# A change to a kernel

A Trainium2 kernel in Tile for eight cores. Each change is traced through the code before it is run; then its result is given, and at the end why.

## The inputs

From the reference program:

~~~python
D_MODEL = 1024
BATCH = 1
SEQ = 256
DEPTH = 2
GRID_W = 64
CTX_LEN = 256
EPS = 1e-6
N_HEADS = 8
Q_LORA = 384
KV_LORA = 256
QK_NOPE = 64
QK_ROPE = 32
V_HEAD = 64
ROPE_BASE = 10000.0
Q_BLOCK = 128
ATTN_SCALE = (QK_NOPE + QK_ROPE) ** -0.5
HY_WIDTH = 512
HY_EMB = 17
HY_FILTER_HIDDEN = 64
HY_DECAY_MIN = -math.log(1e-2) / 1.5
HY_DECAY_MAX = -math.log(1e-2) / 0.3
D_FF = 2816
N_EXPERTS = 8
TOP_K = 2
N_DENSE = (DEPTH + 1) // 2
N_MOE = DEPTH // 2
KV_START = Q_LORA
HY_START = KV_START + KV_LORA + QK_ROPE
GATE_START = HY_START + 3 * HY_WIDTH
IN_COLS = GATE_START + 2 * D_MODEL
kernel_name = 'hybrid_mla_hyena_moe_dit_trunk'
~~~

The reference program's inputs, by name, type and shape, before any split over the cores:

~~~text
x: bfloat16 [1, 256, 1024]
c: bfloat16 [1, 1024]
ctx: bfloat16 [1, 256, 1024]
c_ctx: bfloat16 [1024]
w_mod: bfloat16 [2, 1024, 6144]
b_mod: bfloat16 [2, 6144]
norm1_g: bfloat16 [2, 1024]
norm2_g: bfloat16 [2, 1024]
w_in: bfloat16 [2, 1024, 4256]
q_norm_g: bfloat16 [2, 384]
kv_norm_g: bfloat16 [2, 256]
w_uq: bfloat16 [2, 384, 768]
w_uk: bfloat16 [2, 256, 512]
w_uv: bfloat16 [2, 256, 512]
hy_short_w: bfloat16 [2, 3, 1536]
hy_short_b: bfloat16 [2, 1536]
hy_w1: bfloat16 [2, 17, 64]
hy_b1: bfloat16 [2, 64]
hy_w2: bfloat16 [2, 64, 64]
hy_b2: bfloat16 [2, 64]
hy_w3: bfloat16 [2, 64, 1024]
hy_freq: bfloat16 [2, 64]
hy_decay: bfloat16 [2, 2, 512]
hy_bias: bfloat16 [2, 512]
w_br_attn: bfloat16 [2, 512, 1024]
w_br_hy: bfloat16 [2, 512, 1024]
w_out: bfloat16 [2, 1024, 1024]
ffn_w_gate: bfloat16 [1, 1024, 2816]
ffn_w_up: bfloat16 [1, 1024, 2816]
ffn_w_down: bfloat16 [1, 2816, 1024]
moe_router: bfloat16 [1, 1024, 8]
moe_w_gate: bfloat16 [1, 8, 1024, 2816]
moe_w_up: bfloat16 [1, 8, 1024, 2816]
moe_w_down: bfloat16 [1, 8, 2816, 1024]
final_g: bfloat16 [1024]
~~~

## The kernel

This version passes the check below. Parts that the changes do not touch are left out, as marked.

~~~python
import math
import numpy as np
import concourse.bass as bass
from concourse import mybir
BF = mybir.dt.bfloat16
F16 = mybir.dt.float16
F32 = mybir.dt.float32
U32 = mybir.dt.uint32
ACT = mybir.ActivationFunctionType
ALU = mybir.AluOpType
AX = mybir.AxisListType
CORES = ("core_a", "core_b", "hbm")
GROUPS = [list(range(8))]
EPS = 1e-6
D = 1024
def input_shard_spec():
    return {
        "x": (None, CORES, None),
        "ctx": (None, CORES, None),
        "w_mod": (None, None, CORES),
        "b_mod": (None, CORES),
        "w_uq": (None, None, CORES),
# ... lines 23 to 33 left out
def _tables():
# ... lines 35 to 58 left out
    col = np.tile(np.arange(64, dtype=f32), 4)
# ... lines 60 to 98 left out
    h[0, 768:800] = 1
    t["pk16"] = np.ascontiguousarray(h[:, 128:576])
    t["ident"] = np.eye(128, dtype=np.float16)
    t["iota"] = np.tile(np.arange(256, dtype=f32)[None, :], (128, 1))
    t["eye8"] = np.eye(8, dtype=f32)
    return t
def kernel(tc, ins, outs):
    nc = tc.nc
    T = {k: nc.inline_tensor(v, name="tab_" + k) for k, v in _tables().items()}
    spid = nc.sync.partition_id()
    V, S, G, PE = nc.vector, nc.scalar, nc.gpsimd, nc.tensor
# ... lines 110 to 112 left out
    with stack:
        P = stack.enter_context(tc.sbuf_pool(name="p1", bufs=1))
        P2 = stack.enter_context(tc.sbuf_pool(name="p2", bufs=2))
        PS = stack.enter_context(tc.psum_pool(name="psmm", bufs=6))
        PT = stack.enter_context(tc.psum_pool(name="pstr", bufs=2))
        def sb(name, shape, dt=F32, tag=None, pool=P):
            return pool.tile(shape, dt, name=name, tag=tag or name)
        def mm_ps(name, shape=(128, 512)):
            return PS.tile(list(shape), F32, name=name, tag="mm")
        def tr_ps(name, shape, dt=F16):
            return PT.tile(list(shape), dt, name=name, tag="tr")
        adma = nc.scalar.dma_start
        hold = [None]
        def after(ins):
            hold[0] = ins.ins
        flight = []
        def dma(out, in_, slow=1, room=2.5):
            d = nc.sync.dma_start(out=out, in_=in_)
            sync = mybir.DependencyInfo(mybir.DependencyClass.Sync, mybir.DependencyReason.DATA)
            if hold[0] is not None:
                tc.add_manual_dep(d.ins, hold[0].name, sync, reason="bulk load behind the exchange")
            t = 0.0
            for i_, c_ in reversed(flight):
                if t >= room:
                    tc.add_manual_dep(d.ins, i_.name, sync, reason="few loads in flight")
                    break
                t += c_
            size = math.prod(out.shape) * (4 if out.dtype == F32 else 2)
            flight.append((d.ins, size * slow / 330e3))
            return d
        warm = sb("warm", [1, 8], F32)
        V.memset(warm[:], 0.0)
        S.activation(warm[:, 0:1], warm[:, 1:2], ACT.Silu)
        def table(func, ins):
            with tc.issue_after(ins.ins):
                S.activation(warm[:, 2:3], warm[:, 1:2], func)
        gdma = nc.gpsimd.dma_start
        rows = sb("rows", [64, 128], BF)
        rowb = sb("rowb", [32, 128], BF)
        cc_in = sb("cc_in", [128, 2, 8], BF)
        adma(out=cc_in[:, 0, :], in_=ins["c"].rearrange("o (p k) -> p (o k)", k=8))
        adma(out=cc_in[:, 1, :], in_=ins["c_ctx"].rearrange("(p k) -> p k", k=8))
        wmods, wlats, whgs, wuqs, wuks, wuvs, wbrs, wouts = {}, {}, {}, {}, {}, {}, {}, {}
        def load_wmod(l):
            wmods[l] = sb("wmod%d" % l, [128, 8, 768], BF, tag="wmod")
            wv = ins["w_mod"][l].rearrange("(p k) n -> p k n", k=8)
            return [lambda kk=kk: dma(out=wmods[l][:, kk:kk + 2, :], in_=wv[:, kk:kk + 2, :]) for kk in range(0, 8, 2)]
        for f in load_wmod(0):
            f()
        id16 = sb("id16", [128, 128], F16)
        adma(out=id16[:], in_=T["ident"][:, :])
        adma(out=rows[0:12, :], in_=ins["b_mod"].rearrange("l (i n) -> (l i) n", n=128))
        adma(out=rows[12:28, :], in_=ins["norm1_g"].rearrange("l (k p) -> (l k) p", p=128))
        for i, nm in enumerate(("hy_b1", "hy_b2", "hy_freq")):
            gdma(out=rows[28 + i:29 + i, :], in_=ins[nm].rearrange("(o l) k -> o (l k)", o=1))
        hw1 = sb("hw1", [17, 2, 64], BF)
        adma(out=hw1[:], in_=ins["hy_w1"].rearrange("l k n -> k l n"))
        zf = sb("zf", [17, 256], F32)
        adma(out=zf[:], in_=T["zfeat"][:, :])
        hw2 = sb("hw2", [128, 64], BF)
        adma(out=hw2[:], in_=ins["hy_w2"].rearrange("l k n -> (l k) n"))
        x2 = sb("x2", [128, 512])
        x2b = sb("x2b", [128, 512], BF, tag="tB")
        for s, nm in ((0, "x"), (1, "ctx")):
            for h in range(2):
                gdma(out=x2b[h * 64 + s * 32:h * 64 + s * 32 + 32, :],
                     in_=ins[nm][0][:, h * 512:(h + 1) * 512])
        gdma(out=rowb[0:16, :], in_=ins["norm2_g"].rearrange("l (k p) -> (l k) p", p=128))
        gdma(out=rowb[16:22, :], in_=ins["q_norm_g"].rearrange("l (k p) -> (l k) p", p=128))
        gdma(out=rowb[22:26, :], in_=ins["kv_norm_g"].rearrange("l (k p) -> (l k) p", p=128))
        ident = id16[:]
        k32 = sb("k32", [128, 264], F32)
        def load_win(l):
            wv = ins["w_in"][l].rearrange("(k p) n -> p k n", p=128)
            wl = sb("wlat%d" % l, [128, 8, 672], BF, tag="wlat")
            wlats[l] = wl
            return [lambda kk=kk: dma(out=wl[:, kk:kk + 2, :], in_=wv[:, kk:kk + 2, 0:672]) for kk in range(0, 8, 2)]
        def load_whg(l):
            wv = ins["w_in"][l].rearrange("(k p) n -> p k n", p=128)
            wh = sb("whg%d" % l, [128, 8, 448], BF, tag="whg")
            whgs[l] = wh
            return ([lambda g=g: dma(out=wh[:, :, g * 64:(g + 1) * 64],
                                     in_=wv[:, :, ds(spid * 64 + 672 + g * 512, 64)], slow=2) for g in range(3)]
                    + [lambda g=g: dma(out=wh[:, :, 192 + g * 128:192 + (g + 1) * 128],
                                       in_=wv[:, :, ds(spid * 128 + 2208 + g * 1024, 128)], slow=2) for g in (1, 0)])
        def load_attn(l):
            a = sb("wuqr%d" % l, [128, 3, 96], BF, tag="wuqr")
            dma(out=a[:], in_=ins["w_uq"][l].rearrange("(k p) n -> p k n", p=128))
            b = sb("wukvr%d" % l, [128, 2, 2, 64], BF, tag="wukvr")
            dma(out=b[:, 0], in_=ins["w_uk"][l].rearrange("(k p) n -> p k n", p=128))
            dma(out=b[:, 1], in_=ins["w_uv"][l].rearrange("(k p) n -> p k n", p=128))
            wuqs[l], wuks[l] = a, b
        def load_out(l):
            wb = sb("wbr%d" % l, [128, 8, 128], BF, tag="wbr")
            dma(out=wb[0:64], in_=ins["w_br_attn"][l].rearrange("(r p) n -> p r n", p=64), slow=2)
            dma(out=wb[64:128], in_=ins["w_br_hy"][l].rearrange("(r p) n -> p r n", p=64), slow=2)
            wbrs[l] = wb
            wo = sb("wout%d" % l, [128, 8, 1024], BF, tag="wout")
            wv = ins["w_out"][l].rearrange("(k p) n -> p k n", p=128)
            wouts[l] = wo
            return [lambda kk=kk: dma(out=wo[:, kk:kk + 1, :], in_=wv[:, kk:kk + 1, :]) for kk in range(8)]
        dma(out=k32[:], in_=T["pk32"][:, :])
        hw3 = sb("hw3", [128, 2, 64], BF)
# ... lines 216 to 218 left out
        for l in range(2):
            dma(out=hw3[l * 64:(l + 1) * 64], in_=ins["hy_w3"][l].rearrange("k (f c) -> k f c", f=2)[:, :, ds(spid * 64, 64)])
            dma(out=hdec[:, l], in_=ins["hy_decay"][l][:, ds(spid * 64, 64)].partition_broadcast(128))
        dftm = sb("dftm", [128, 2, 512], F16)
        wl0 = load_win(0)
        wl0[0]()
        wl0[1]()
        krow = sb("krow", [128, 64], F32)
        def load_mixer_small():
            dma(out=krow[64:128, :], in_=T["krow"][:, :, :].rearrange("c a b -> (c a) b")[ds(spid * 64, 64), :])
            for l in range(2):
                dma(out=hbias[:, l], in_=ins["hy_bias"][l][ds(spid * 64, 64)].partition_broadcast(128))
            dma(out=hsw[0:6], in_=ins["hy_short_w"].rearrange("l j (g c) -> (l j) g c", g=3)[:, :, ds(spid * 64, 64)])
            dma(out=hsw[6:8], in_=ins["hy_short_b"].rearrange("l (g c) -> l g c", g=3)[:, :, ds(spid * 64, 64)])
            dma(out=dftm[:], in_=T["dft"][:, :, :])
        k16 = sb("k16", [128, 448], F16)
        idftm = sb("idftm", [128, 4, 256], F16)
        ropeq = sb("ropeq", [128, 256], F32)
        fg = sb("fg", [128, 8, 704], BF, tag="ffnw")
        fgv = ins["ffn_w_gate"][0].rearrange("(k p) n -> p k n", p=128)
        fuv = ins["ffn_w_up"][0].rearrange("(k p) n -> p k n", p=128)
        fd = sb("fd", [128, 3, 1024], BF, tag="ffnd")
        iota = sb("iota", [128, 256], F32)
        selc = sb("selc", [128, 8], F32)
        rtr = sb("rtr", [128, 8, 8], BF)
        fing = sb("fing", [128, 256], BF)
        def load_hyena_consts():
            dma(out=idftm[:], in_=T["idft"][:, :, :])
        def load_ffn():
            for kk in range(0, 8, 4):
                dma(out=fg[:, kk:kk + 4, 0:352], in_=fgv[:, kk:kk + 4, :])
                dma(out=fg[:, kk:kk + 4, 352:704], in_=fuv[:, kk:kk + 4, :])
        def load_ffn_down():
            for i in range(2):
                dma(out=fd[:, i, :], in_=ins["ffn_w_down"][0][i * 128:(i + 1) * 128, :])
            dma(out=fd[0:96, 2, :], in_=ins["ffn_w_down"][0][256:352, :])
        def load_moe_small():
            dma(out=iota[:], in_=T["iota"][:, :])
            dma(out=selc[:], in_=T["eye8"][:, :].rearrange("a b -> (a b)")[ds(spid * 8, 8)].partition_broadcast(128))
            dma(out=rtr[:], in_=ins["moe_router"][0].rearrange("(k p) e -> p k e", p=128))
            for q in range(4):
                dma(out=fing[q * 32:(q + 1) * 32, :], in_=ins["final_g"][q * 256:(q + 1) * 256].partition_broadcast(32))
        moe_q = []
        def moe_load(n):
            for _ in range(n):
                if moe_q:
                    moe_q.pop(0)()
        prm = sb("prm", [128, 31], F32)
        prb = sb("prb", [128, 26], F32)
        pst = tr_ps("prm_ps", [128, 72], BF)
        ident_b = sb("ident_b", [128, 128], BF)
        V.tensor_copy(ident_b[:], ident)
        PE.transpose(pst[:, 0:31], rows[0:31, :], ident_b[0:31, 0:31])
        V.tensor_copy(prm[:], pst[:, 0:31])
        silc = sb("silc", [128, 8, 2], F16)
        S.activation(silc[:].rearrange("p k s -> p s k"), cc_in[:], ACT.Silu)
        def late_params():
            psb = tr_ps("prb_ps", [128, 72], BF)
            PE.transpose(psb[:, 0:26], rowb[0:26, :], ident_b[0:26, 0:26])
            V.tensor_copy(prb[:], psb[:, 0:26])
        def n1g(l):
            return prm[:, 12 + l * 8:20 + l * 8]
        def n2g(l):
            return prb[:, l * 8:(l + 1) * 8]
        cw_vx = sb("cw_vx", [128, 8], F32)
        cw_x0 = sb("cw_x0", [64, 8], F32)
        def conv_params():
            pst = tr_ps("cw_ps", [128, 16], BF)
            PE.transpose(pst[:, 0:8], hsw[:].rearrange("a g c -> a (g c)")[:, 0:128], ident_b[0:8, 0:8])
            PE.transpose(pst[0:64, 8:16], hsw[:].rearrange("a g c -> a (g c)")[:, 128:192], ident_b[0:8, 0:8])
            V.tensor_copy(cw_vx[:], pst[:, 0:8])
            V.tensor_copy(cw_x0[:], pst[0:64, 8:16])
        modt, grow = {}, {}
        def send(cc, sem, out, in_, pattern, sizes=None, kind="repeat"):
            return cc.remote_dma_broadcast_einops(out, in_, remote_sem=sem, sizes=sizes, **{kind: pattern})
        def mod_cols(l):
            ps = mm_ps("ad_ps", (128, 6, 2))
            mine = sb("admine%d" % l, [128, 6, 2], F32)
            for i in range(6):
                for k in range(8):
                    PE.matmul(ps[:, i, :], lhsT=wmods[l][:, k, i * 128:(i + 1) * 128], rhs=silc[:, k, :],
                              start=(k == 0), stop=(k == 7))
            last = V.tensor_tensor(mine[:], ps[:], prm[:, l * 6:l * 6 + 6].unsqueeze(2).to_broadcast([128, 6, 2]), ALU.add)
            ev = sb("adall%d" % l, [128, 8, 12], F32)
            return mine[:].rearrange("p a b -> p (a b)"), ev, last
        def mod_use(l, ev):
            evb = ev[:].rearrange("p r (i s) -> p (r i) s", s=2)
            for part in range(2):
                A = sb("moda%d%d" % (l, part), [128, 8, 2], F32)
                g = n1g(l) if part == 0 else n2g(l)
                b0 = part * 24
                V.scalar_tensor_tensor(A[:], evb[:, b0 + 8:b0 + 16, :], 1.0,
                                       g.unsqueeze(2).to_broadcast([128, 8, 2]), ALU.add, ALU.mult)
                modt[l, part] = (A, evb[:, b0:b0 + 8, :].unsqueeze(2))
            return evb
        def mod_gates(l, evb):
            res = []
            n = 2 if l == 0 else 1
            for i in range(2):
                gb = sb("gb", [128, 8, n, 32], F16, tag="gb")
                src = evb[:, 16 + 24 * i:24 + 24 * i, 0:n]
                V.tensor_scalar(gb[:], src.unsqueeze(3).to_broadcast([128, 8, n, 32]), 0.5 if i == 0 else 1.0, None, ALU.mult)
                gp = mm_ps("grow_ps")
                w = 512 if l == 0 else 256
                for k in range(8):
                    q, kk = (k // 4, k % 4) if l == 0 else (k // 2, k % 2)
                    m = n * 32
                    PE.matmul(gp[q * m:(q + 1) * m, kk * 128:(kk + 1) * 128], lhsT=gb[:, k].rearrange("p s t -> p (s t)"),
                              rhs=ident, start=True, stop=True, tile_position=(0, q * m))
                gt = sb("grow%d_%d" % (l, i), [128, w], F16, tag="g%s%d" % ("rs"[l], i))
                S.activation(gt[:], gp[:, 0:w], ACT.Copy)
                res.append(gt)
            grow[l] = res
        def allgather(out, in_, pattern, sizes=None):
            with tc.collective(replica_groups=GROUPS, shared_outs=[out], sems=1) as cc:
                (recv,) = cc.sems
                inc = cc.remote_dma_broadcast_einops(out, in_, remote_sem=recv, repeat=pattern, sizes=sizes)
                cc.wait_inc(recv, inc, acquire=[out])
        def alltoall(out, in_, pattern, sizes=None):
            with tc.collective(replica_groups=GROUPS, shared_outs=[out], sems=1) as cc:
                (recv,) = cc.sems
                inc = cc.remote_dma_broadcast_einops(out, in_, remote_sem=recv, rearrange=pattern, sizes=sizes)
                cc.wait_inc(recv, inc, acquire=[out])
# ... lines 342 to 347 left out
        def sin_of(fb, src_ps, b, fr, nm):
            MAG = 12582912.0
            a = fb[:, 0:256]
            V.tensor_scalar(a, src_ps, b, fr, ALU.add, ALU.mult)
            n_ = fb[:, 256:512]
            V.tensor_scalar(n_, a, 1.0 / (2 * math.pi), MAG, ALU.mult, ALU.add)
            V.tensor_scalar(n_, n_, MAG, 2 * math.pi, ALU.subtract, ALU.mult)
            V.tensor_tensor(a, a, n_, ALU.subtract)
            V.tensor_scalar(a, a, math.pi, -math.pi, ALU.min, ALU.max)
            o = fb[:, 512 + 256 * nm:768 + 256 * nm]
            return o, S.activation(o, a, ACT.Sin)
        def hyena_filters():
            fb = sb("fb", [128, 2048], F32, tag="agB")
            V.tensor_copy(hw1f[:], hw1[:].rearrange("p l n -> p (l n)"))
            for l in range(2):
                V.tensor_copy(hw2f[l * 64:(l + 1) * 64, l * 64:(l + 1) * 64], hw2[l * 64:(l + 1) * 64, :])
            ps = mm_ps("f1", (128, 256))
            PE.matmul(ps[:], lhsT=hw1f[:], rhs=zf[:], start=True, stop=True)
            h1, _ = sin_of(fb, ps[:], prm[:, 28:29], prm[:, 30:31], 0)
            ps = mm_ps("f2", (128, 256))
            PE.matmul(ps[:], lhsT=hw2f[:], rhs=h1, start=True, stop=True)
            h2, sin2 = sin_of(fb, ps[:], prm[:, 29:30], prm[:, 30:31], 1)
            w3 = fb[:, 1024:1152]
            V.tensor_copy(w3, hw3[:].rearrange("p a b -> p (a b)"))
            dabs = fb[:, 512:768].rearrange("p (l n) -> p l n", l=2)
            kf = fb[:, 1152:1664]
            kk = kf.rearrange("p (l i n) -> p l i n", l=2, i=2)
            with tc.issue_after(sin2.ins):
                S.activation(dabs, hdec[:].rearrange("p l a b -> p l (a b)"), ACT.Abs)
                for i in range(2):
                    S.activation(kk[:, :, i, :], dabs, ACT.Exp, scale=k32[:, 259 + i:260 + i])
            return fb, h2, w3, kf, kk
        def hyena_spectra(fb, h2, w3, kf, kk):
            for l in range(2):
                ps = mm_ps("f3", (128, 256))
                for i in range(2):
                    PE.matmul(ps[:, i * 128:(i + 1) * 128], lhsT=h2[l * 64:(l + 1) * 64, i * 128:(i + 1) * 128],
                              rhs=w3[l * 64:(l + 1) * 64, :], start=True, stop=True)
                V.tensor_tensor(kk[:, l], kk[:, l], ps[:].rearrange("p (i n) -> p i n", i=2), ALU.mult)
            V.memset(kk[0:1, :, 0, 64:128], 0.0)
            ka = fb[:, 0:256].bitcast(F16)
            S.activation(ka, kf, ACT.Abs)
            kav = ka.rearrange("p (l i n) -> p l i n", l=2, i=2)
            ps = mm_ps("f4", (128, 2, 128))
            for i in range(2):
                PE.matmul(ps[:], lhsT=ones16[:], rhs=kav[:, :, i, :], start=(i == 0), stop=(i == 1))
            rn1 = fb[:, 1664:1920].rearrange("p (l f c) -> p l f c", l=2, f=2)
            rn = fb[:, 1920:2048].rearrange("p (l c) -> p l c", l=2)
            V.tensor_copy(rn1, ps[:].rearrange("p l (f c) -> p l f c", f=2))
            V.tensor_tensor(rn, rn1[:, :, 0], rn1[:, :, 1], ALU.add)
            V.reciprocal(rn, rn)
            k4 = kf.rearrange("p (l m c) -> p l m c", l=2, m=4)
            V.tensor_tensor(k4, k4, rn.unsqueeze(2).to_broadcast([128, 2, 4, 64]), ALU.mult)
            sd = sb("sd", [128, 2, 2, 2, 64], F16)
            kv = kf.rearrange("p (l i f c) -> p (l i) f c", l=2, i=2, f=2)
            for q, op in enumerate((ALU.add, ALU.subtract)):
                V.tensor_tensor(sd[:, q].rearrange("p l i c -> p (l i) c"), kv[:, :, 0, :], kv[:, :, 1, :], op)
            ps = mm_ps("f5", (128, 4, 2, 64))
            for ft in range(4):
                for i in range(2):
                    PE.matmul(ps[:, ft], lhsT=dftm[:, i, ft * 128:(ft + 1) * 128],
                              rhs=sd[:, 0 if ft < 2 else 1, :, i, :], start=(i == 0), stop=(i == 1))
            pn = mm_ps("f6", (1, 2, 64))
            for i in range(2):
                PE.matmul(pn[:], lhsT=dftm[:, i, 256:257], rhs=sd[:, 0, :, i, :], start=(i == 0), stop=(i == 1))
            p1 = sb("fp1", [128, 2, 2, 64], F32)
            p2 = sb("fp2", [128, 2, 2, 64], F32)
            p4 = sb("fp4", [128, 2, 2, 64], F32)
            V.tensor_tensor(p1[:], ps[:, 0:2], hbias[:].unsqueeze(1).to_broadcast([128, 2, 2, 64]), ALU.add)
            V.tensor_copy(p2[:], ps[:, 2:4])
            V.memset(p2[0:1, 0], 0.0)
            G.tensor_copy(p4[:], p1[:])
            V.tensor_tensor(p4[0:1, 0], pn[:], hbias[0:1], ALU.add)
            for l in range(2):
                filt[l] = (p1[:, :, l, :], p2[:, :, l, :], p4[:, :, l, :])
        I32 = mybir.dt.int32
        def rsqrt4(src, eps, nm):
            w = sb("rq" + nm, [128, 8], F32, tag="rq", pool=P2)
            x, x4, y, t, z, t2, z2 = (w[:, i:i + 1] for i in range(7))
            V.tensor_scalar(x, src, eps, None, ALU.add)
            V.tensor_scalar(x4, src, eps, 0.25, ALU.add, ALU.mult)
            V.tensor_scalar(y.bitcast(I32), x.bitcast(I32), -0.5, float(0x5F3759DF), ALU.mult, ALU.add)
            V.scalar_tensor_tensor(t, y, x, y, ALU.mult, ALU.mult)
            V.scalar_tensor_tensor(z, t, -3.0, y, ALU.add, ALU.mult)
            V.scalar_tensor_tensor(t2, z, x4, z, ALU.mult, ALU.mult)
            V.scalar_tensor_tensor(z2, t2, -3.0, z, ALU.add, ALU.mult)
            return z2
        def row_rstd(xt, width, pair, nm):
            junk = sb("junk", [128, 512], BF, tag="tA")
            ss = sb("ss" + nm, [128, 1], F32)
            S.activation(junk[:, 0:width], xt, ACT.Square, accum_out=ss[:])
            ps = mm_ps("ss_ps", (128, 1))
            PE.matmul(ps[:], lhsT=pair, rhs=ss[:], start=True, stop=True)
            return rsqrt4(ps[:], D * EPS, nm)
        def norm_pre(nm):
            r = row_rstd(x2[:], 512, k32[:, 0:128], nm)
            xn = sb("xn", [128, 512], F16, tag="xn")
            V.tensor_scalar(xn[:], x2[:], r, 8.0, ALU.mult, ALU.mult)
            pt = tr_ps("xnT", [128, 4, 128])
            for j in range(4):
                PE.transpose(pt[:, j, :], xn[:, j * 128:(j + 1) * 128], ident)
            return pt
        def norm_T(l, part, pt):
            A, ev = modt[l, part]
            hl = sb("hl", [128, 8, 64], F16, tag="hl")
            ptv = pt[:].rearrange("c j (h s t) -> c h j s t", h=2, s=2)
            tmp = sb("hltmp", [128, 8, 2, 32], F32, tag="tB")
            fin = []
            for h in range(2):
                hs_ = slice(h * 4, (h + 1) * 4)
                V.tensor_tensor(tmp[:, hs_], ptv[:, h], A[:, hs_].unsqueeze(3).to_broadcast([128, 4, 2, 32]), ALU.mult)
                fin.append(V.tensor_tensor(hl[:, hs_].rearrange("p k (s t) -> p k s t", s=2), tmp[:, hs_],
                                           ev[:, hs_, 0, :].unsqueeze(3).to_broadcast([128, 4, 2, 32]), ALU.add))
            return hl, fin
        attw = {}
        def attn_weights(l):
            wq = sb("wqx%d" % l, [128, 3, 128], F16, tag="wqx")
            for j in range(3):
                g = prb[:, 16 + l * 3 + j:17 + l * 3 + j]
                V.tensor_scalar(wq[:, j, 0:96], wuqs[l][:, j, :], g, None, ALU.mult)
            V.tensor_copy(wq[:, :, 96:112], wq[:, :, 80:96])
            V.tensor_copy(wq[:, :, 112:128], wq[:, :, 64:80])
            wkv = sb("wkv%d" % l, [128, 2, 2, 64], F16, tag="wkv")
            for j in range(2):
                g = prb[:, 22 + l * 2 + j:23 + l * 2 + j]
                V.tensor_scalar(wkv[:, :, j, :], wuks[l][:, :, j, :], g, None, ALU.mult)
            attw[l] = (wq, wkv)
        def mixer(l, w, pt):
            nq = 2 if l == 0 else 1
            TW = 64 if l == 0 else 32
            NT = 8 * TW
            W = nq * 256
            hT = sb("hT%d" % l, [128, 8, 8, TW], F16, tag="agA")
            LT = sb("LT%d" % l, [128, 8, 384], F16, tag="agL")
            hl, fin = norm_T(l, 0, pt)
            src = hl
            if l == 1:
                src = sb("hl1", [128, 8, 32], F16)
                fin[1] = S.activation(src[:], hl[:, :, 0:32], ACT.Copy)
            cc_ = tc.collective(replica_groups=GROUPS, shared_outs=[hT[:], LT[:]], sems=2)
            cc = cc_.__enter__()
            inc = send(cc, cc.sems[0], hT[:].rearrange("p r k t -> p r (k t)"),
                       src[:].rearrange("p k t -> p (k t)"), "R p f -> S p R f")
            w["hT"](fin[1])
            cc.wait_inc(cc.sems[0], inc, acquire=[hT[:]])
            lat = mm_ps("lat", (128, 384))
            for k in range(8):
# ... lines 495 to 503 left out
            t1 = sb("kr1", [128, 32], F32, tag="kr1")
            t2 = sb("kr2", [128, 32], F32, tag="kr2")
            V.tensor_tensor(t1[64:128], lat[64:128, 256:288], krow[64:128, 0:32], ALU.mult)
            V.tensor_tensor(t2[64:128, 0:16], lat[64:128, 272:288], krow[64:128, 32:48], ALU.mult)
            V.tensor_tensor(t2[64:128, 16:32], lat[64:128, 256:272], krow[64:128, 48:64], ALU.mult)
            G.memset(st[64:128, 256:320], 0.0)
            V.tensor_tensor(st[64:128, 320:384].rearrange("p (a b) -> p a b", a=2),
# ... lines 511 to 520 left out
            inc = send(cc, cc.sems[1], LT[:], lt[:], "R p f -> S p R f")
            cc.wait_inc(cc.sems[1], inc, acquire=[LT[:]])
            cc_.__exit__(None, None, None)
            w["LT"](lti)
            wh = whgs[l]
            hTv = hT[:].rearrange("p r k (s t) -> p k s r t", t=32)
            def proj(c0, m):
                ps = mm_ps("proj")
                for k in range(8):
                    PE.matmul(ps[0:m, 0:W], lhsT=wh[:, k, c0:c0 + m], rhs=hTv[:, k],
                              start=(k == 0), stop=(k == 7))
                return ps
# ... lines 533 to 545 left out
            OC = sb("OC%d" % l, [128, 8, W], F16, tag="agB")
# ... lines 547 to 568 left out
            YY = sb("YY", [128, 4, 2, 64], F16, tag="YY")
            ta = sb("ya", [128, 2, 2, 64], F32, tag="ya")
            tb = sb("yb", [128, 2, 2, 64], F32, tag="yb")
            tc_ = sb("yc", [128, 2, 2, 64], F32, tag="tA")
            td = sb("yd", [128, 2, 2, 64], F32, tag="sg")
            def bc(p_):
                return p_.unsqueeze(2).to_broadcast([128, 2, nq, 64])
# ... lines 576 to 615 left out
                dg = sb("dg", [128, 128], F16, tag="dg", pool=P2)
# ... lines 617 to 648 left out
            cc_.__exit__(None, None, None)
            w["att"](oi)
            w["gates"]()
            mT = sb("mT%d" % l, [128, 8, TW], F16, tag="mT")
            m1 = sb("m1", [128, 512], F32, tag="tA")
            m2 = sb("m2", [128, 512], F32, tag="tB")
            mR = sb("mR%d" % l, [128, 8, TW], F16, tag="mR")
            ph = mm_ps("ph")
            pa = mm_ps("pa")
# ... lines 658 to 660 left out
            for s in range(nq):
# ... lines 662 to 665 left out
                mi = V.tensor_tensor(mT[:, :, s * 32:(s + 1) * 32], m1[:, sl].rearrange("p (r t) -> p r t", r=8),
                                     m2[:, sl].rearrange("p (r t) -> p r t", r=8), ALU.add)
            alltoall(mR[:], mT[:], "R p S f -> S p R f")
            w["mR"](mi)
            mix = mm_ps("mix")
            ncol = 512 if l == 0 else 256
            for k in range(8):
                for h in range(1024 // ncol):
                    PE.matmul(mix[h * TW:(h + 1) * TW, 0:ncol], lhsT=mR[:, k, :],
                              rhs=wouts[l][:, k, h * ncol:(h + 1) * ncol], start=(k == 0), stop=(k == 7),
                              tile_position=(0, h * TW))
            xr = x2 if l == 0 else x1
            tmp = sb("rtmp", [128, 512], F32, tag="tA")
            V.tensor_tensor(tmp[:, 0:ncol], mix[:, 0:ncol], grow[l][0][:], ALU.mult)
            V.tensor_tensor(xr[:], xr[:], tmp[:, 0:ncol], ALU.add)
        x1 = sb("x1", [128, 256], F32)
        wgv = ins["moe_w_gate"][0, 0].rearrange("(k p) n -> p k n", p=128)
# ... lines 683 to 687 left out
        def queue_group(t_):
            g = nxt[0]
            nxt[0] += 1
            wgu[g] = t_
            for a, wv in ((0, wgv), (1, wuv_)):
                for kk in (0, 4):
                    moe_q.append(lambda a=a, wv=wv, kk=kk: dma(
                        out=t_[:, a, kk:kk + 4], in_=wv[:, kk:kk + 4, g * 256:(g + 1) * 256]))
        def queue_down(t_, n):
            for i in range(n):
                f = nxt[1]
                if f >= 22:
                    return
                nxt[1] += 1
                wdt[f] = t_[:, i * 1024:(i + 1) * 1024]
                moe_q.append(lambda f=f: dma(out=wdt[f], in_=wdv[:, f, :]))
        def gview(ap):
            return ap.rearrange("p (a k n) -> p a k n", a=2, k=8)
        for g in range(4):
            queue_group(gview(sb("wgu%d" % g, [128, 4096], BF)[:]))
        mine, ev, last = mod_cols(0)
        V.tensor_copy(x2[:], x2b[:])
        pt0 = norm_pre("n10")
        fparts = hyena_filters()
        allgather(ev[:], mine, "R p f -> S p R f")
        late_params()
        evb0 = mod_use(0, ev)
        after(last)
        wl0[2]()
        wl0[3]()
        load_mixer_small()
        wh0 = load_whg(0)
        for f in wh0[0:3]:
            f()
        def l0_hT(i_):
            after(i_)
            for f in wh0[3:5]:
                f()
            load_attn(0)
            load_hyena_consts()
            dma(out=k16[:], in_=T["pk16"][:, :])
            dma(out=ropeq[:], in_=T["ropeq"][:, :])
        def l0_LT(i_):
            after(i_)
            wo0.extend(load_out(0))
            for f in load_win(1):
                f()
            moe_load(4)
            conv_params()
            hyena_spectra(*fparts)
            with tc.issue_after(i_.ins):
                attn_weights(0)
        wo0 = []
        def l0_hy(i_):
            after(i_)
            for f in wo0[0:4]:
                f()
            moe_load(2)
        def l0_att(i_):
            after(i_)
            for f in wo0[4:8]:
                f()
        def l0_mR(i_):
            after(i_)
            load_ffn()
            load_ffn_down()
            for f in load_wmod(1):
                f()
        mixer(0, dict(hT=l0_hT, LT=l0_LT, conv=lambda: None, hy=l0_hy, att=l0_att, mR=l0_mR, gates=lambda: mod_gates(0, evb0)), pt0)
        hl, fin = norm_T(0, 1, norm_pre("n20"))
        h2T = sb("h2T", [128, 8, 8, 64], F16, tag="agA")
        with tc.collective(replica_groups=GROUPS, shared_outs=[h2T[:]], sems=2) as cc:
            for hh in range(2):
                inc = send(cc, cc.sems[hh], h2T[:, :, hh * 4:hh * 4 + 4, :].rearrange("p r k t -> p r (k t)"),
                           hl[:, hh * 4:hh * 4 + 4, :].rearrange("p k t -> p (k t)"), "R p f -> S p R f")
                cc.wait_inc(cc.sems[hh], inc, acquire=[h2T[:, :, hh * 4:hh * 4 + 4, :]])
        after(fin[1])
        for f in load_whg(1):
            f()
        load_attn(1)
        wo1 = load_out(1)
        for f in wo1:
            f()
        load_moe_small()
        moe_load(100)
        act = sb("fact", [128, 3, 4, 8, 16], BF, tag="th")
        for ft in range(3):
            m = 128 if ft < 2 else 96
            pg = mm_ps("pg")
            pu = mm_ps("pu")
            for kh in range(2):
                for o_, ps in ((0, pg), (352, pu)):
                    for k in range(kh * 4, kh * 4 + 4):
                        PE.matmul(ps[0:m], lhsT=fg[:, k, o_ + ft * 128:o_ + ft * 128 + m], rhs=h2T[:, :, k, :],
                                  start=(k == 0), stop=(k == 7))
            sg = sb("sg", [128, 512], F32, tag="sg")
            si = S.activation(sg[0:m], pg[0:m], ACT.Silu)
            acti = V.tensor_tensor(act[0:m, ft].rearrange("p i r t -> p r i t"),
                            sg[0:m].rearrange("p (r i t) -> p r i t", r=8, i=4),
# ... lines 787 to 789 left out
        YR = sb("YR", [128, 4, 2, 512], BF, tag="agC")
# ... lines 791 to 793 left out
        for h in range(2):
            for i in range(4):
                ps = mm_ps("dn")
                for ft in range(3):
                    m = 128 if ft < 2 else 96
                    PE.matmul(ps[:], lhsT=act[0:m, ft, i].rearrange("p r t -> p (r t)"), rhs=fd[0:m, ft, h * 512:(h + 1) * 512],
                              start=(ft == 0), stop=(ft == 2))
                if i % 2 == 0:
                    yi = V.tensor_copy(y0[:, i, h, :], ps[:])
                else:
                    S.activation(y0[:, i, h, :], ps[:], ACT.Copy)
            inc = send(cc, cc.sems[h], YR[:, :, h, :], y0[:, :, h, :], "R (S p) i n -> S (R p) i n", sizes=dict(i=4),
                       kind="rearrange")
            cc.wait_inc(cc.sems[h], inc, acquire=[YR[:, :, h, :]])
        cc_.__exit__(None, None, None)
        after(yi)
        mine, ev1, last = mod_cols(1)
        allgather(ev1[:], mine, "R p f -> S p R f")
        with tc.issue_after(yi.ins):
            attn_weights(1)
        for h in range(2):
            for i in range(4):
                PE.matmul(fo[h * 64:(h + 1) * 64, :], lhsT=k16[:, i * 64:64 + i * 64], rhs=YR[:, i, h, :],
                          start=(i == 0), stop=(i == 3), tile_position=(0, h * 64))
        tmp = sb("rtmp", [128, 512], F32, tag="tA")
        V.tensor_tensor(tmp[:], fo[:], grow[0][1][:], ALU.mult)
        V.tensor_tensor(x2[:], x2[:], tmp[:], ALU.add)
        pt1 = norm_pre("n11")
        evb1 = mod_use(1, ev1)
        tw = sb("wgu4", [128, 6144], BF, tag="wmod")
        queue_group(gview(tw[:, 0:4096]))
# ... lines 825 to 829 left out
        def l1_hT(i_):
            after(i_)
            moe_load(4)
        def l1_LT(i_):
            after(i_)
            t_ = sb("wd_wlat", [128, 5120], BF, tag="wlat")
            queue_group(gview(t_[:, 0:4096]))
            queue_down(t_[:, 4096:5120], 1)
            moe_load(8)
        def l1_hy(i_):
            after(i_)
            moe_load(6)
            for q in range(4):
                h = q // 2
                V.tensor_copy(x1[q * 32:(q + 1) * 32, :], x2[h * 64:h * 64 + 32, (q % 2) * 256:(q % 2 + 1) * 256])
        def l1_att(i_):
            after(i_)
            queue_group(gview(sb("wgu7", [128, 4096], BF, tag="agA")[:]))
            queue_group(gview(sb("wgu9", [128, 4096], BF, tag="y0")[:]))
            queue_down(sb("wd_whg", [128, 3072], BF, tag="whg")[:], 3)
            moe_load(6)
        def l1_mR(i_):
            after(i_)
            moe_load(8)
        mixer(1, dict(hT=l1_hT, LT=l1_LT, conv=lambda: None, hy=l1_hy, att=l1_att, mR=l1_mR, gates=lambda: mod_gates(1, evb1)), pt1)
        queue_group(gview(sb("wgu8", [128, 4096], BF, tag="agC")[:]))
        queue_down(sb("wd_agL", [128, 3072], BF, tag="agL")[:], 3)
        queue_group(gview(sb("wgu10", [128, 4096], BF, tag="agB")[:]))
        queue_down(sb("wd_out", [128, 8192], BF, tag="wout")[:], 8)
        queue_down(sb("wd_th", [128, 2048], BF, tag="th")[:], 2)
        XA = sb("XA", [128, 2, 1024], F16, tag="mr4")
        CM = sb("CM", [128, 2, 8], F32)
        r = row_rstd(x1[:], 256, k32[:, 128:256], "n21")
        xn = sb("xn1", [128, 256], F16)
        xi = V.tensor_scalar(xn[:], x1[:], r, 8.0, ALU.mult, ALU.mult)
        cc_ = tc.collective(replica_groups=GROUPS, shared_outs=[XA[:], CM[:]], sems=2)
        cc = cc_.__enter__()
        inc = 0
        for q in range(4):
            inc += send(cc, cc.sems[0], XA[:, :, q * 256:(q + 1) * 256], xn[q * 32:(q + 1) * 32, :],
                        "R (i p) n -> S (R p) i n", sizes=dict(i=2))
        cc.wait_inc(cc.sems[0], inc, acquire=[XA[:]])
        after(xi)
        moe_load(4)
        A2, ev2 = modt[1, 1]
        pt = tr_ps("xn1T", [128, 2, 128])
        for j in range(2):
            PE.transpose(pt[:, j, :], xn[:, j * 128:(j + 1) * 128], ident)
        hl2 = sb("hl2", [128, 4, 2, 32], F16)
        ta = sb("hl2t", [128, 4, 2, 32], F32, tag="tB")
        ptv = pt[:].rearrange("c j (q t) -> c q j t", q=4)
        av = A2[:, :, 0].rearrange("p (q j) -> p q j", j=2)
        bv = ev2[:, :, 0, 0].rearrange("p (q j) -> p q j", j=2)
        V.tensor_tensor(ta[:], ptv, av.unsqueeze(3).to_broadcast([128, 4, 2, 32]), ALU.mult)
        V.tensor_tensor(hl2[:], ta[:], bv.unsqueeze(3).to_broadcast([128, 4, 2, 32]), ALU.add)
        lg = mm_ps("lg", (32, 8))
# ... lines 886 to 905 left out
        cmi = V.tensor_tensor(cm[:], cmb[:, 0], cmb[:, 1], ALU.add)
        inc = send(cc, cc.sems[1], CM[:], cm[:], "R (i p) e -> S (R p) i e", sizes=dict(i=2))
        cc.wait_inc(cc.sems[1], inc, acquire=[CM[:]])
        cc_.__exit__(None, None, None)
        after(cmi)
        moe_load(100)
        CMs = sb("CMs", [128, 2, 8], F32)
        V.tensor_tensor(CMs[:], CM[:], selc[:].unsqueeze(1).to_broadcast([128, 2, 8]), ALU.mult)
# ... lines 914 to 919 left out
        pos = mm_ps("pos", (128, 2))
        PE.matmul(pos[:, 0:1], lhsT=k16[:, 320:448], rhs=msk[:, 0:1], start=True, stop=True)
        PE.matmul(pos[:, 1:2], lhsT=k16[:, 320:448], rhs=msk[:, 1:2], start=True, stop=False)
        PE.matmul(pos[:, 1:2], lhsT=ones16[:], rhs=msk[:, 0:1], start=False, stop=True)
        poss = sb("poss", [128, 2], F32)
        V.tensor_copy(poss[:], pos[:, 0:2])
        cnt = sb("cnt", [1, 1], mybir.dt.int32)
        yo = [sb("yo0", [128, 2, 512], BF, tag="idftm"), sb("yo1", [128, 2, 512], BF, tag="x2")]
        def moe_hidden(s0, n, nm):
            oh = sb("oh", [128, 2, 96], F16, tag="oh")
            ohw = sb("ohw", [128, 2, 96], F16, tag="ohw")
# ... lines 931 to 974 left out
        def moe_sum(fo, MRh, h):
            for q in (2 * h, 2 * h + 1):
                for i in range(2):
                    PE.matmul(fo[q * 32:(q + 1) * 32, :], lhsT=k16[:, 256 + i * 32:288 + i * 32],
                              rhs=MRh[:, i, (q % 2) * 256:(q % 2 + 1) * 256], start=(i == 0), stop=(i == 1), tile_position=(0, q * 32))
        ohT0, ma0 = moe_hidden(0, 96, "a")
# ... lines 981 to 986 left out
        ET = mybir.EngineType
        cval = nc.values_load(cnt[0:1, 0:1], min_val=0, max_val=256)
        MR = [sb("MR0", [128, 2, 512], BF, tag="tA"), sb("MR1", [128, 2, 512], BF, tag="sg")]
        cc_ = tc.collective(replica_groups=GROUPS, shared_outs=[MR[0][:], MR[1][:]], sems=2)
        cc = cc_.__enter__()
        for h in range(2):
            moe_down(ohT0, ma0, 96, h)
            inc = send(cc, cc.sems[h], MR[h][:], yo[h][:], "R (S p) i n -> S (R p) i n", sizes=dict(i=2), kind="rearrange")
            cc.wait_inc(cc.sems[h], inc, acquire=[MR[h][:]])
        cc_.__exit__(None, None, None)
        with tc.If(cval > 96):
            for s0 in (96, 176):
# ... lines 999 to 1014 left out
                ohT = sb("ohTb", [128, 2, 128], F16, tag="ohTb")
                pt = tr_ps("ohTp2", [128, 2, 128])
                for i in range(2):
                    PE.transpose(pt[0:n, i, :], ohw[:, i, :], ident)
                V.tensor_copy(ohT[0:n], pt[0:n])
                mb = sb("mactb", [128, 22, 80], F16, tag="mactb")
                for g in range(11):
# ... lines 1022 to 1024 left out
                    sg = sb("msg2", [80, 256], F32, tag="msg", pool=P2)
                    S.activation(sg[:], pg[:, 0, :], ACT.Silu)
                    at = sb("mat", [80, 256], F16, tag="mat")
                    V.tensor_tensor(at[:], sg[:], pg[:, 1, :], ALU.mult)
                    pt = tr_ps("matT", [128, 2, 80])
                    for f in range(2):
                        PE.transpose(pt[:, f, :], at[:, f * 128:(f + 1) * 128], ident[0:80, 0:80])
                    V.tensor_copy(mb[:, 2 * g:2 * g + 2, :], pt[:])
                for h in range(2):
                    moe_down(ohT, mb, n, h)
                    MR2 = sb("MR2", [128, 2, 512], BF, tag="tB")
                    alltoall(MR2[:], yo[h][:], "R (S p) i n -> S (R p) i n", sizes=dict(i=2))
                    f2 = mm_ps("fo2", (128, 256))
                    moe_sum(f2, MR2, h)
                    hp_ = slice(h * 64, (h + 1) * 64)
                    t2 = sb("rtmp2", [128, 256], F32, tag="zT2")
                    V.tensor_tensor(t2[hp_], f2[hp_], grow[1][1][hp_], ALU.mult)
                    V.tensor_tensor(x1[hp_], x1[hp_], t2[hp_], ALU.add)
        fo = mm_ps("fo1", (128, 256))
        for h in range(2):
            moe_sum(fo, MR[h], h)
        tmp = sb("rtmpf", [128, 256], F32, tag="rf")
        V.tensor_tensor(tmp[:], fo[:], grow[1][1][:], ALU.mult)
        V.tensor_tensor(x1[:], x1[:], tmp[:], ALU.add)
        r = row_rstd(x1[:], 256, k32[:, 128:256], "nf")
        ob = sb("ob", [128, 256], BF)
        tmp = sb("rtmpo", [128, 512], F32, tag="tA")
        V.tensor_scalar(tmp[:, 0:256], x1[:], r, 8.0, ALU.mult, ALU.mult)
        V.tensor_tensor(ob[:], tmp[:, 0:256], fing[:], ALU.mult)
        OA = sb("OA", [128, 2, 1024], BF, tag="mr4")
        with tc.collective(replica_groups=GROUPS, shared_outs=[OA[:]], sems=1) as cc:
            (recv,) = cc.sems
            inc = 0
            for q in range(4):
                inc += cc.remote_dma_broadcast_einops(OA[:, :, q * 256:(q + 1) * 256], ob[q * 32:(q + 1) * 32, :],
                                                      remote_sem=recv, repeat="R (i p) n -> S (R p) i n", sizes=dict(i=2))
            cc.wait_inc(recv, inc, acquire=[OA[:]])
        ov = outs[0][0].rearrange("(r i p) n -> i r p n", i=2, p=16)
# ... lines 1063 to 1065 left out
~~~

## The check

Each version is built for the chip and then run in the instruction-level simulator with its race detector on. The run must end, and the outputs must be finite and agree with the reference within bounds. A version can fail by a data race, a semaphore race, a deadlock, NaN or inf, wrong values, a read of memory that it has not written, or a refusal by the build. The simulator fills memory that was never written with NaN and refuses most reads of bytes that still belong to an earlier tile. Tile gives a tile its slot at its first write; tiles of one tag take their slots in the order in which the code first writes them, while other ready work may be reordered; a deadlock over slots is found when the kernel is built. The race detector takes semaphore waits and drains, with what follows from them, as order. Queue order serves between TensorE's matmuls and transposes, except in the row-tile case below; on another engine it does not order a compute instruction's write after an earlier compute instruction's read, whatever the distance. It also counts as data races, when nothing orders them, two engines on one PSUM bank and 32-partition quadrant, reads included; two matmuls from different row tiles of one tiling mode into one bank and quadrant; and two Pool instructions in which different Q7 cores both read or both write the same 16 partitions, the cores being counted from each operand's start partition. A wait on an engine's compute instruction covers its earlier compute instructions. Most reads of SBUF or PSUM bytes last written under another tensor's name are refused, padding included.

## Change 1, to the kernel above

~~~diff
--- before.py
+++ after.py
@@ -142,13 +142,16 @@
             return d
         warm = sb("warm", [1, 8], F32)
         V.memset(warm[:], 0.0)
-        S.activation(warm[:, 0:1], warm[:, 1:2], ACT.Silu)
         def table(func, ins):
             with tc.issue_after(ins.ins):
                 S.activation(warm[:, 2:3], warm[:, 1:2], func)
         gdma = nc.gpsimd.dma_start
         rows = sb("rows", [64, 128], BF)
         rowb = sb("rowb", [32, 128], BF)
+        zf = sb("zf", [17, 256], F32)
+        adma(out=zf[:], in_=T["zfeat"][:, :])
+        hw1 = sb("hw1", [17, 2, 64], BF)
+        adma(out=hw1[:], in_=ins["hy_w1"].rearrange("l k n -> k l n"))
         cc_in = sb("cc_in", [128, 2, 8], BF)
         adma(out=cc_in[:, 0, :], in_=ins["c"].rearrange("o (p k) -> p (o k)", k=8))
         adma(out=cc_in[:, 1, :], in_=ins["c_ctx"].rearrange("(p k) -> p k", k=8))
@@ -160,17 +163,15 @@
         for f in load_wmod(0):
             f()
         id16 = sb("id16", [128, 128], F16)
-        adma(out=id16[:], in_=T["ident"][:, :])
+        for i, nm in enumerate(("hy_b1", "hy_b2", "hy_freq")):
+            gdma(out=rows[28 + i:29 + i, :], in_=ins[nm].rearrange("(o l) k -> o (l k)", o=1))
+        gdma(out=id16[:], in_=T["ident"][:, :])
         adma(out=rows[0:12, :], in_=ins["b_mod"].rearrange("l (i n) -> (l i) n", n=128))
         adma(out=rows[12:28, :], in_=ins["norm1_g"].rearrange("l (k p) -> (l k) p", p=128))
-        for i, nm in enumerate(("hy_b1", "hy_b2", "hy_freq")):
-            gdma(out=rows[28 + i:29 + i, :], in_=ins[nm].rearrange("(o l) k -> o (l k)", o=1))
-        hw1 = sb("hw1", [17, 2, 64], BF)
-        adma(out=hw1[:], in_=ins["hy_w1"].rearrange("l k n -> k l n"))
-        zf = sb("zf", [17, 256], F32)
-        adma(out=zf[:], in_=T["zfeat"][:, :])
         hw2 = sb("hw2", [128, 64], BF)
-        adma(out=hw2[:], in_=ins["hy_w2"].rearrange("l k n -> (l k) n"))
+        ld = adma(out=hw2[:], in_=ins["hy_w2"].rearrange("l k n -> (l k) n"))
+        with tc.issue_after(ld.ins):
+            S.activation(warm[:, 0:1], warm[:, 1:2], ACT.Silu)
         x2 = sb("x2", [128, 512])
         x2b = sb("x2b", [128, 512], BF, tag="tB")
         for s, nm in ((0, "x"), (1, "ctx")):
@@ -230,7 +231,6 @@
                 dma(out=hbias[:, l], in_=ins["hy_bias"][l][ds(spid * 64, 64)].partition_broadcast(128))
             dma(out=hsw[0:6], in_=ins["hy_short_w"].rearrange("l j (g c) -> (l j) g c", g=3)[:, :, ds(spid * 64, 64)])
             dma(out=hsw[6:8], in_=ins["hy_short_b"].rearrange("l (g c) -> l g c", g=3)[:, :, ds(spid * 64, 64)])
-            dma(out=dftm[:], in_=T["dft"][:, :, :])
         k16 = sb("k16", [128, 448], F16)
         idftm = sb("idftm", [128, 4, 256], F16)
         ropeq = sb("ropeq", [128, 256], F32)
@@ -301,9 +301,9 @@
             last = V.tensor_tensor(mine[:], ps[:], prm[:, l * 6:l * 6 + 6].unsqueeze(2).to_broadcast([128, 6, 2]), ALU.add)
             ev = sb("adall%d" % l, [128, 8, 12], F32)
             return mine[:].rearrange("p a b -> p (a b)"), ev, last
-        def mod_use(l, ev):
+        def mod_use(l, ev, parts=(0, 1)):
             evb = ev[:].rearrange("p r (i s) -> p (r i) s", s=2)
-            for part in range(2):
+            for part in parts:
                 A = sb("moda%d%d" % (l, part), [128, 8, 2], F32)
                 g = n1g(l) if part == 0 else n2g(l)
                 b0 = part * 24
@@ -440,12 +440,14 @@
             PE.matmul(ps[:], lhsT=pair, rhs=ss[:], start=True, stop=True)
             return rsqrt4(ps[:], D * EPS, nm)
         def norm_pre(nm):
+            xn = sb("xn", [128, 512], F16, tag="xn")
             r = row_rstd(x2[:], 512, k32[:, 0:128], nm)
-            xn = sb("xn", [128, 512], F16, tag="xn")
-            V.tensor_scalar(xn[:], x2[:], r, 8.0, ALU.mult, ALU.mult)
-            pt = tr_ps("xnT", [128, 4, 128])
+            V.tensor_copy(xn[:], x2[:])
+            dg = sb("dgn", [128, 128], F16)
+            V.tensor_scalar(dg[:], ident, r, 8.0, ALU.mult, ALU.mult)
+            pt = tr_ps("xnT", [128, 4, 128], F32)
             for j in range(4):
-                PE.transpose(pt[:, j, :], xn[:, j * 128:(j + 1) * 128], ident)
+                PE.matmul(pt[:, j, :], lhsT=xn[:, j * 128:(j + 1) * 128], rhs=dg[:], start=True, stop=True)
             return pt
         def norm_T(l, part, pt):
             A, ev = modt[l, part]
@@ -705,36 +707,37 @@
             return ap.rearrange("p (a k n) -> p a k n", a=2, k=8)
         for g in range(4):
             queue_group(gview(sb("wgu%d" % g, [128, 4096], BF)[:]))
+        fparts = hyena_filters()
         mine, ev, last = mod_cols(0)
         V.tensor_copy(x2[:], x2b[:])
         pt0 = norm_pre("n10")
-        fparts = hyena_filters()
         allgather(ev[:], mine, "R p f -> S p R f")
-        late_params()
-        evb0 = mod_use(0, ev)
+        evb0 = mod_use(0, ev, (0,))
         after(last)
         wl0[2]()
         wl0[3]()
         load_mixer_small()
         wh0 = load_whg(0)
-        for f in wh0[0:3]:
-            f()
         def l0_hT(i_):
             after(i_)
-            for f in wh0[3:5]:
+            for f in wh0[0:3]:
                 f()
+            dma(out=dftm[:], in_=T["dft"][:, :, :])
             load_attn(0)
-            load_hyena_consts()
-            dma(out=k16[:], in_=T["pk16"][:, :])
             dma(out=ropeq[:], in_=T["ropeq"][:, :])
         def l0_LT(i_):
             after(i_)
+            load_hyena_consts()
+            for f in wh0[3:5]:
+                f()
+            dma(out=k16[:], in_=T["pk16"][:, :])
             wo0.extend(load_out(0))
             for f in load_win(1):
                 f()
             moe_load(4)
+            late_params()
+            mod_use(0, ev, (1,))
             conv_params()
-            hyena_spectra(*fparts)
             with tc.issue_after(i_.ins):
                 attn_weights(0)
         wo0 = []
@@ -753,7 +756,7 @@
             load_ffn_down()
             for f in load_wmod(1):
                 f()
-        mixer(0, dict(hT=l0_hT, LT=l0_LT, conv=lambda: None, hy=l0_hy, att=l0_att, mR=l0_mR, gates=lambda: mod_gates(0, evb0)), pt0)
+        mixer(0, dict(hT=l0_hT, LT=l0_LT, conv=lambda: hyena_spectra(*fparts), hy=l0_hy, att=l0_att, mR=l0_mR, gates=lambda: mod_gates(0, evb0)), pt0)
         hl, fin = norm_T(0, 1, norm_pre("n20"))
         h2T = sb("h2T", [128, 8, 8, 64], F16, tag="agA")
         with tc.collective(replica_groups=GROUPS, shared_outs=[h2T[:]], sems=2) as cc:
@@ -769,7 +772,7 @@
         for f in wo1:
             f()
         load_moe_small()
-        moe_load(100)
+        moe_load(6)
         act = sb("fact", [128, 3, 4, 8, 16], BF, tag="th")
         for ft in range(3):
             m = 128 if ft < 2 else 96
@@ -807,6 +810,7 @@
             cc.wait_inc(cc.sems[h], inc, acquire=[YR[:, :, h, :]])
         cc_.__exit__(None, None, None)
         after(yi)
+        moe_load(100)
         mine, ev1, last = mod_cols(1)
         allgather(ev1[:], mine, "R p f -> S p R f")
         with tc.issue_after(yi.ins):
@@ -847,7 +851,7 @@
             queue_group(gview(sb("wgu7", [128, 4096], BF, tag="agA")[:]))
             queue_group(gview(sb("wgu9", [128, 4096], BF, tag="y0")[:]))
             queue_down(sb("wd_whg", [128, 3072], BF, tag="whg")[:], 3)
-            moe_load(6)
+            moe_load(4)
         def l1_mR(i_):
             after(i_)
             moe_load(8)
@@ -870,7 +874,7 @@
                         "R (i p) n -> S (R p) i n", sizes=dict(i=2))
         cc.wait_inc(cc.sems[0], inc, acquire=[XA[:]])
         after(xi)
-        moe_load(4)
+        moe_load(3)
         A2, ev2 = modt[1, 1]
         pt = tr_ps("xn1T", [128, 2, 128])
         for j in range(2):
@@ -1037,13 +1041,13 @@
                     f2 = mm_ps("fo2", (128, 256))
                     moe_sum(f2, MR2, h)
                     hp_ = slice(h * 64, (h + 1) * 64)
-                    t2 = sb("rtmp2", [128, 256], F32, tag="zT2")
+                    t2 = sb("rtmp2", [128, 256], F32, tag="yb")
                     V.tensor_tensor(t2[hp_], f2[hp_], grow[1][1][hp_], ALU.mult)
                     V.tensor_tensor(x1[hp_], x1[hp_], t2[hp_], ALU.add)
         fo = mm_ps("fo1", (128, 256))
         for h in range(2):
             moe_sum(fo, MR[h], h)
-        tmp = sb("rtmpf", [128, 256], F32, tag="rf")
+        tmp = sb("rtmpf", [128, 256], F32, tag="ya")
         V.tensor_tensor(tmp[:], fo[:], grow[1][1][:], ALU.mult)
         V.tensor_tensor(x1[:], x1[:], tmp[:], ALU.add)
         r = row_rstd(x1[:], 256, k32[:, 128:256], "nf")
~~~

### Trace

1. Hunks, in order.
 - Prologue: the `warm` Silu leaves its old place; `zf` and `hw1` load first on the scalar queue; `id16` moves to `gdma`; `rows[28:31]` loads earlier; Silu is issued after `ld`.
 - `load_mixer_small` loses `dftm`.
 - `mod_use` gains `parts`.
 - `norm_pre`: `xn` holds unscaled x2, new tile `dgn` [128,128] F16, `pt` becomes F32 (tag "tr"), matmuls replace transposes.
 - `hyena_filters` precedes `mod_cols`; `late_params` and part 1 of `mod_use` move to `l0_LT`; `wh0`, `dftm`, `idftm`, `k16` loads move.
 - `hyena_spectra` moves from `l0_LT` to the `conv` hook.
 - `moe_load` counts: 100 becomes 6, then 100 after `yi`; 6 becomes 4; 4 becomes 3.
 - Tags: `rtmp2` "zT2" to "yb"; `rtmpf` "rf" to "ya".

2. Prologue. Is each byte written before its reader? `PE.transpose(pst[:, 0:31], rows[0:31, :], ...)` needs rows 0:12, 12:28, 28:31; all three loads still stand before it. `ident_b` copies `ident`, and `id16` is written by `gdma(out=id16[:]...)` earlier in the code. The queue changed, but Tile tracks the tile, so the reader waits for that DMA's completion. `hw1` [17,2,64] and `zf` [17,256] keep shape. The Silu reads `warm[:, 1:2]`, written by `V.memset(warm[:], 0.0)`. The edge goes from the Silu back to `ld`, a load that needs nothing from the Silu, so no cycle arises.

3. `norm_pre` arithmetic. `lhsT=xn[:, j*128:(j+1)*128]` is [128 tokens,128 channels], `rhs=dg[:]` is [128 tokens,128]. The product at (c,t) is the sum over t' of xn[t',c]·dg[t',t], which is x2[t,c]·8·r[t]. The earlier text formed x2·r·8 and transposed it: the same value and layout. `rsqrt4` returns about 4/sqrt(sum), so 8·r is about 32/sqrt(sum), near 1 for unit rows; F16 holds it. x2 in F16 adds a rounding of about 2^-11, comparable with the earlier F16 rounding of `xn`.

4. `norm_pre` in PSUM. [128,4,128] F32 is 2048 bytes, exactly one bank. Does `start=True` for j=1 spoil j=0? The Trainium skill's PSUM page says the flag clears bits over the bank and quadrants, not data. Each j is a single-matmul group with disjoint columns and nothing accumulates afterwards, so the data remain. Operands are both F16 in SBUF and the output is F32 in PSUM: legal. `norm_T` reads `pt` as `c h j s t`, independent of dtype, on VectorE with its other input in SBUF.

5. Slots for `norm_pre`. "tr" has 2 slots: `prm_ps`, then `xnT` are first written. Formerly `prb_ps` followed while `xnT` waited; now it follows `norm_T`'s reads. `xn` is merely named earlier; its first write is `V.tensor_copy(xn[:], x2[:])`. `dgn` has its own tag at bufs=1 and three uses; each is finished with after its four matmuls, which need nothing from the next use. It adds 256 bytes; growth is small.

6. `hyena_filters` first. `fb` (agB) needs `hw1f`, `zf`, `prm[:, 28:31]`, `k32`, `hdec`, `hw3`, all loaded above. "mm" takes f1, f2, then `ad_ps`, `ss_ps`: 6 slots, each evacuated by its own consumer. The f2 matmul waits on a Sin that needs no `mod_cols` result; no cycle.

7. `mod_use` split. Call (0,) reads `n1g`, in `prm`. Call (1,) in `l0_LT` reads `n2g`, hence `prb`; `late_params()` stands directly above it. `attn_weights(0)`, also a `prb` reader, comes below. `modt[0, 1]` is set before `norm_T(0, 1, ...)` after the mixer. `evb0` is a view of all of `ev`, returned by either call, so `mod_gates(0, evb0)` is unaffected.

8. Moved loads. `wh0[0:3]` in `l0_hT` and `wh0[3:5]` in `l0_LT` precede `wh = whgs[l]` and `proj`, which follow `w["LT"](lti)`. `wuqs`/`wuks` still load in hT, before `attn_weights`. `conv_params` reads `hsw`, still in `load_mixer_small`. `k16`: its 448 columns are used as 0:256 (FFN sum), 256:320 (`moe_sum`), 320:448 (`pos`); every printed reader is after the mixer. `idftm` has no printed reader before `l0_LT`; its use in the mixer is in left-out lines. Each `after(i_)` makes loads wait on `fin[1]` or `lti`, and no printed producer of those reads the newly delayed loads.

9. `hyena_spectra` in `conv`. Its inputs: `dftm` loaded in hT, `hbias` in `load_mixer_small`, `ones16`, `fb` views. `filt` must be filled before the mixer reads it. Could `OC`, also "agB", be first written before the spectra finish with `fb`, giving a slot deadlock? `OC = sb("OC%d" % l, ..., tag="agB")` takes no slot at that call. The place of `w["conv"]()` and the opening of `OC`'s collective are in left-out lines. The hook's key "conv" and the `YY` products that use filters suggest a place before the inverse transform; no printed line settles it. This stays an open point, not a fault.

10. Expert loads. The initial queue is 4 groups × 4 = 16. `l0_LT` pops 4, `l0_hy` 2, the new call 6, the call after `yi` the last 4: empty before `queue_group(gview(tw...))`, as before. `wmod` for `tw` is written only after that, past `mod_cols(1)`. In layer 1 the smaller pops (4 and 3) only delay: order in `moe_q` is unchanged and the final `moe_load(100)` drains it before the printed expert phase. Does a delay put a first write behind a later tile of the same tag? wgu7 (agA), wgu9 (y0), wd_whg (whg) show no later tile of those tags in the printed code, and popping is FIFO. Nothing up to `cmi` in the printed lines reads them.

11. Tags at the end. "ya" and "yb" were [128,2,2,64] F32, 1024 bytes; `rtmpf` and `rtmp2` are 256 F32, also 1024. Their mixer tiles end with mixer 1. `t2[hp_]` is written and then read on the same 64 partitions; `rtmpf` is written whole. No byte of the old name is read.

12. Weighing. No printed line gives a fault. The riskiest new access is the spectra's use of `fb` beside `OC` in "agB"; it closes if the hook precedes `OC`'s first write, which is unseen. The riskiest printed one, `n2g` in the late `mod_use`, closes with `late_params()` just above. The forecast is a pass, with a slot deadlock as the residual danger.

Verdict before the run: it passes the check (chance of passing: 77 in 100).

### Result

The version passed the check.

## Why change 1 passed

A near version read memory that it had not written, or went out of bounds:

~~~text
concourse.bass_interp.WorkerFailure: Worker process crashed during simulation: 1 (exit code 1), 2 (exit code 1), 3 (exit code 1), 4 (exit code 1), 8 (exit code 1)
Worker 1 raised RuntimeError: Attempt to read data for sbuf tensor prb_168 (id: 35) accessed memory that's uninitialized
(The other workers' errors are in this exception's `raised`, and on stderr.)
~~~

From that version to this one:

~~~diff
--- before.py
+++ after.py
@@ -302,7 +302,7 @@
             ev = sb("adall%d" % l, [128, 8, 12], F32)
             return mine[:].rearrange("p a b -> p (a b)"), ev, last
-        def mod_use(l, ev):
+        def mod_use(l, ev, parts=(0, 1)):
             evb = ev[:].rearrange("p r (i s) -> p (r i) s", s=2)
-            for part in range(2):
+            for part in parts:
                 A = sb("moda%d%d" % (l, part), [128, 8, 2], F32)
                 g = n1g(l) if part == 0 else n2g(l)
@@ -713,5 +713,5 @@
         pt0 = norm_pre("n10")
         allgather(ev[:], mine, "R p f -> S p R f")
-        evb0 = mod_use(0, ev)
+        evb0 = mod_use(0, ev, (0,))
         after(last)
         wl0[2]()
@@ -737,4 +737,5 @@
             moe_load(4)
             late_params()
+            mod_use(0, ev, (1,))
             conv_params()
             with tc.issue_after(i_.ins):
~~~

The easiest break is `prb`. Change 1 moves `late_params()`, its only printed writer through `V.tensor_copy(prb[:], psb[:, 0:26])`, from before the layer-0 `mod_use` into `l0_LT`, which runs inside the mixer. Part 1 of `mod_use` calls `n2g(l)`, which returns `prb[:, l * 8:(l + 1) * 8]`, columns 0 to 7 for layer 0.

The near version has the same late `late_params()` but still calls `mod_use(0, ev)` with both parts right after the allgather. The code therefore reads `prb` before any instruction writes it, and a later writer cannot serve an earlier read. Its message fits: uninitialized data in `prb_168`.

The passing version calls `mod_use(0, ev, (0,))` there, which reads `ev` and, of the norm gains, only `n1g`, from `prm`. It places `mod_use(0, ev, (1,))` directly below `late_params()`. The consumer of `modt[0, 1]`, `norm_T(0, 1, norm_pre("n20"))`, stands after the mixer, so the delay is harmless.

In the kernel before the change, `late_params()` stood just above `mod_use(0, ev)` and protected the same read. The deciding rule is the check's: most reads of memory never written are refused, the near version's VectorE read of `prb` among them. The message shows it applied.

On a chip. No chip run of this version is shown, and a pass in the simulator leaves that open.

The trace in hindsight. The forecast was right. Step 7 decided it: part 0 takes its gain from `prm`, not `prb`, and `late_params()` stands directly above the part-1 call. Step 12 names the same read, though it ranks the spectra higher.

Step 3 is false in "[128 tokens,128 channels]": the 128 rows of `x2` are two column halves of 64 tokens, 32 from `x` and 32 from `ctx`. The matrix identity is unaffected. Step 6 is false in counting `hw1f` among what is loaded above: `hyena_filters` writes it itself, by `V.tensor_copy(hw1f[:], ...)` from `hw1`, which is loaded above. The order it argues for still holds.

Step 9 rests on left-out lines for the place of the `conv` hook and of the `filt` readers. The pass settles that open doubt, including the feared "agB" slot deadlock, for the check. Steps 8 and 10 likewise speak only for printed readers.

To carry over. When a parameter load's unpacking is moved later, list every read of the unpacked tile, including reads through helpers such as `n2g`, and check that each stands below the new place of the write in code order.
